# A change to a kernel

A Trainium2 kernel in raw Bass. Each change is traced through the code before it is run; then its result is given, and at the end why.

## The inputs

From the reference program:

~~~python
D_MODEL = 1024
BATCH = 1
SEQ = 256
DEPTH = 2
CHUNK = 64
Q_BLOCK = 128
D_MIX = D_MODEL
N_GROUPS = 4
GROUP_WIDTH = D_MIX // N_GROUPS
HEAD_DIM = 64
GROUP_HEADS = GROUP_WIDTH // HEAD_DIM
MLA_Q_LORA = D_MODEL // 4
MLA_KV_LORA = D_MODEL // 8
MLA_NOPE = HEAD_DIM
MLA_ROPE = HEAD_DIM // 2
MLA_V = HEAD_DIM
ROPE_BASE = 10000.0
DIFF_QK = HEAD_DIM // 2
IDX_HEADS = 8
IDX_DIM = 32
TOPK_MAX = 256
CONV_WIDTH = 3
NUM_BUCKETS = 32
MAX_DISTANCE = 128
N_BIAS_HEADS = 2 * GROUP_HEADS + GROUP_HEADS
NORM_EPS = 1e-6
NEG = -1e30
IN_COLS = sum(w for _, w in IN_SPLITS)
GRID_W = 64
CTX_LEN = 256
WIN_H = 8
WIN_W = 16
HD_A = 64
H_A = D_MODEL // 2 // HD_A
H_B = 4
DV_B = D_MODEL // 2 // H_B
DK_B = DV_B // 2
MLSTM_CHUNK = 64
HD_C = 128
H_C = D_MODEL // HD_C
KV_C = max(H_C // 4, 1)
ROPE_THETA = 10000.0
N_EXPERTS = 16
EXP_PER_GROUP = N_EXPERTS // N_GROUPS
TOP_K = 2
D_FF_EXPERT = D_MODEL // 2
N_EVEN = (DEPTH + 1) // 2
N_ODD = DEPTH // 2
D_MIX_2 = H_A * HD_A + H_B * DV_B
def setup_inputs(seed=0):
    out = dict(first_inputs(seed))
    for name, value in second_inputs(seed + 1).items():
        if name != "x":
            out[name + "_2"] = value
    return out
def setup_inputs(seed=0):
    import zlib
    import numpy as np
    out = dict(_drawn_inputs(seed))
    spreads = {}
    factors = {'mla_qa_g': 4.393,
     'mla_kva_g': 2.927,
     'na_q_norm_g_2': 4.927,
     'na_k_norm_g_2': 8.0,
     'na_rpb_2': 64.0,
     'gqa_q_norm_g_2': 8.0,
     'gqa_k_norm_g_2': 7.853}
    for name, (base, spread) in spreads.items():
        noise = np.random.default_rng([zlib.crc32(name.encode()), seed]).standard_normal(out[name].shape)
        drawn = base * np.exp(spread * noise) if base else spread * noise
        out[name] = __import__('jax').numpy.asarray(drawn.astype(out[name].dtype))
    for name, factor in factors.items():
        out[name] = (out[name] * factor).astype(out[name].dtype)
    return out
~~~

## The kernel

This version passes the check below. Parts that the changes do not touch are left out, as marked.

~~~python
import math
from contextlib import ExitStack
import numpy as np
import concourse.bass as bass
from concourse import mybir
F32 = mybir.dt.float32
ALU = mybir.AluOpType
ACT = mybir.ActivationFunctionType
AX = mybir.AxisListType.X
P = 128
D = 1024
KC = D // P
S = 256
# ... lines 14 to 17 left out
NEG = -1e30
# ... lines 19 to 27 left out
NBUCKET, MAXDIST = 32, 128
GRID = 64
ROWS = S // GRID
WIN = 16
NAH = 8
EXPERTS = 16
# ... lines 34 to 45 left out
CAP = [96, 64]
# ... lines 47 to 55 left out
         (96, 32, 32, 0, 896, 128), (96, 32, 64, 128, 768, 256)]],
       [[(0, 64, 0, 0, 0, 256), (64, 64, 0, 0, 512, 256)],
        [(0, 64, 0, 0, 256, 256), (64, 64, 0, 0, 768, 256)]]]
# ... lines 59 to 65 stand in the diff
CONST_W = _o
ROW, _o = {}, 0
for _n, _w in (("norm_g", 16), ("final_g", 8), ("mix_g", 16), ("ffn_g", 16), ("c", 8), ("c_ctx", 8), ("qa_g", 4),
# ... lines 69 to 74 left out
INPUTS = ["x", "norm_g", "w_in", "mla_qa_g", "mla_w_uq", "mla_kva_g", "mla_w_ukv", "diff_lambda", "diff_subln_g",
          "conv_w", "w_out", "rel_bias", "final_g", "c_2", "ctx_2", "c_ctx_2", "ada_w_2", "ada_b_2",
          "norm_mix_g_2", "norm_ffn_g_2", "even_w_in_2", "even_w_out_2", "na_q_norm_g_2", "na_k_norm_g_2",
          "na_rpb_2", "mlstm_gate_b_2", "mlstm_norm_g_2", "odd_w_in_2", "odd_w_out_2", "gqa_q_norm_g_2",
# ... lines 79 to 81 left out
def constants():
    t = np.zeros((P, CONST_W), np.float32)
    def put(name, a):
        lo, hi = CONST[name]
# ... lines 86 to 92 stand in the diff
    put("slot", np.tile(np.arange(1, P + 1), (P, 1)))
    for l, c in enumerate(CAP):
        put(f"base{l}", np.tile(np.arange(EXPERTS) * c, (P, 1)))
        put(f"over{l}", np.tile(EXPERTS * c - c + np.arange(EXPERTS) * (P - c), (P, 1)))
    r1 = np.zeros((P, P))
# ... lines 98 to 102 left out
    put("rot1", r1)
    r2 = np.zeros((P, P))
# ... lines 105 to 107 left out
    put("rot2", r2)
    put("halves", (i[:, None] // 64 == i[None, :] // 64))
    put("ones", np.ones((P, P)))
    put("late", 1e30 * (i[:, None] > i[None, :]))
    put("early", 1e30 * (i[:, None] < i[None, :]))
    diag = np.where((i[:, None] < 64) & (i[None, :] >= 64), NEG, 0.0)
    put("chunk", np.concatenate([diag, np.zeros((P, P)), diag], 1))
    pos = np.arange(S, dtype=np.float32)
    inv = (np.float32(10000.0) ** (-np.arange(16, dtype=np.float32) / np.float32(16))).astype(np.float32)
    ang = (pos[None, :] * inv[i % 16][:, None]).astype(np.float32)
    put("cos1", np.cos(ang))
    put("sin1", np.sin(ang))
    inv = (np.float32(10000.0) ** (-np.arange(32, dtype=np.float32) / np.float32(32))).astype(np.float32)
    at = np.stack([(np.arange(S) // GRID), (np.arange(S) % GRID)]).astype(np.float32)
    f = i // 2
    ang = (at[f // 32] * inv[f % 32][:, None]).astype(np.float32)
    put("cos2", np.cos(ang))
    put("sin2", np.sin(ang))
    rel = np.arange(3 * P) - (2 * P - 1)
    nb = NBUCKET // 2
    me = nb // 2
    n = np.abs(rel)
# ... lines 130 to 136 stand in the diff
    put("outside", np.where((c >= start[:, None]) & (c < start[:, None] + WIN), 0.0, -NEG))
    return t
def build(nc, dr, const_d, out_d, bias_d, rpb_d, ada_d, most_d, xrow_d, yrow_d):
    with ExitStack() as ctx:
        def sb(name, shape):
            return ctx.enter_context(nc.sbuf_tensor(name, shape, F32))
        def sem(name):
            return ctx.enter_context(nc.semaphore(name))
        ring = sb("ring", [P, RING, SLOT])
        x_t = sb("x_t", [P, KC, T2])
        h_t = sb("h_t", [P, KC * T2])
        const = sb("const", [P, CONST_W])
        rows_a = sb("rows_a", [P, P])
        rows_b = sb("rows_b", [P, P])
        vec = sb("vec", [P, ROWS_A])
        ada_b = sb("ada_b", [P, ADA_ROWS])
        cond = sb("cond", [P, KC, 32])
        ada_out = sb("ada_out", [P, 2, 512])
        mod = sb("mod", [P, DEPTH, 6 * KC, 2])
        gain = sb("gain", [P, DEPTH, 2, 2, KC])
        na_gq = sb("na_gq", [P, 1])
        lam_in = sb("lam_in", [P, DEPTH * 4 * 32])
        lam_sum = sb("lam_sum", [P, DEPTH * 2])
# ... lines 160 to 166 stand in the diff
        root = sb("root", [P, 2, T2])
        sub_g = sb("sub_g", [P, DEPTH])
        rstd = sb("rstd", [P, T2])
        both_probs = sb("both_probs", [P, 2 * 2 * 512])
        probs = both_probs[:, 0:1024].rearrange("p (u k) -> p u k", u=2)
        probs_t = both_probs[:, 1024:2048].rearrange("p (u k) -> p u k", u=2)
        negmax = sb("negmax", [P, 4, 4])
        total = sb("total", [P, 4, 4])
        inv = sb("inv", [P, 4, 4])
        ARENA = 20400
        arena = sb("arena", [P, ARENA])
        def phase():
            at = [0]
            def take(*shape):
                n = int(np.prod(shape))
                lo = at[0]
                at[0] += n
                assert at[0] <= ARENA, at[0]
                v = arena[:, lo:lo + n]
                if len(shape) == 2:
                    v = v.rearrange("p (a b) -> p a b", a=shape[0])
                if len(shape) == 3:
                    v = v.rearrange("p (a b c) -> p a b c", a=shape[0], b=shape[1])
                return v
            return take
        def tile_of(d, i):
            return d[bass.ds(i * P, P), :]
        def first_of(d, l, e):
            return d[bass.ds(e * CAP[l], CAP[l]), :]
        def cst(name, rows=P):
            lo, hi = CONST[name]
            return const[0:rows, lo:hi]
        ident = cst("ident")
        t1 = phase()
        bias1 = t1(12, S)
# ... lines 202 to 210 left out
        shifted = t1(12 * S)
# ... lines 212 to 237 left out
        near = t2(NAH, 6 * GRID)
# ... lines 239 to 241 left out
        near_raw = arena[:, ARENA - NAH * 6 * GRID:ARENA]
# ... lines 243 to 266 left out
        head_total = sb("head_total", [P, 4, HEADS])
        head_inv = sb("head_inv", [P, 4, HEADS])
# ... lines 269 to 310 left out
        warm = sb("warm", [P, 16])
        FAM = ("proj", "score", "turn", "outp")
        bank = {f: [ctx.enter_context(nc.psum_tensor(f"ps_{f}{i}", [P, 512], F32)) for i in range(2)] for f in FAM}
        filled = {f: sem(f"{f}_filled") for f in FAM}
        drained = {f: sem(f"{f}_drained") for f in FAM}
        ring_loaded = [sem(f"ring_loaded{i}") for i in range(RING)]
        tokens_loaded = sem("tokens_loaded")
        setup_loaded = sem("setup_loaded")
        later_loaded = sem("later_loaded")
# ... lines 320 to 327 stand in the diff
        vector_step = sem("vector_step")
        scalar_step = sem("scalar_step")
# ... lines 330 to 338 left out
        krot_ready = sem("krot_ready")
        qrot_ready = sem("qrot_ready")
# ... lines 341 to 346 stand in the diff
        probs_scaled = sem("probs_scaled")
        y_ready = sem("y_ready")
# ... lines 349 to 358 left out
        near_ready = sem("near_ready")
# ... lines 360 to 458 left out
        BLOCKS = [(kind, e, half) for kind, e in steps_of for half in range(2)]
# ... lines 460 to 491 left out
        mark = {}
# ... lines 493 to 523 left out
        for half in (0, 64):
# ... lines 525 to 541 left out
        def _(pe):
            use = {f: 0 for f in FAM}
            slot = [0]
            def claim(f):
                k = use[f]
                use[f] += 1
                if k >= 2:
                    pe.wait_ge(drained[f], k - 1)
                return bank[f][k % 2]
# ... lines 551 to 557 left out
            def got(f, k):
                pe.wait_ge(drained[f], k)
            def chain(out, pairs, ready=None):
                for i, (w, a) in enumerate(pairs):
                    if ready:
                        ready(i)
                    last = pe.matmul(out, w, a, start=(i == 0), stop=(i == len(pairs) - 1))
                return last
# ... lines 566 to 719 left out
            for l in range(DEPTH):
# ... lines 721 to 723 left out
                chain(b[:, 0:S], [(ckv[:, k, 0:P], h1[:, k, :]) for k in range(KC)]).then_inc(filled["proj"], 1)
# ... lines 725 to 739 left out
                got("proj", k_ckv)
                b = claim("outp")
                pe.matmul(b[:, 0:S], cst("rot1"), ckv_kr[:, 1, :], start=True, stop=True).then_inc(filled["outp"], 1)
# ... lines 743 to 749 left out
                chain(b[:, 0:S], [(cst("ones"), lora_sq[:, k, :]) for k in range(2)])
                chain(b[:, S:2 * S], [(cst("ones"), lora_sq[:, 2, :])]).then_inc(filled["proj"], 1)
                mark["lora", l] = use["proj"]
                feature_major(h1, S)
                got("proj", k_idx)
# ... lines 755 to 757 left out
                for t in range(NB):
                    kn = (t + 1) * P
                    for g in range(4):
                        b = claim("score")
                        rows = slice(32 * g, 32 * g + 32)
                        for j in range(2):
                            last = pe.matmul(b[:, j * kn:(j + 1) * kn], qidx_t[rows, j, t * P:(t + 1) * P],
                                             kidx_t[rows, 0:kn], start=True, stop=True)
                        last.then_inc(filled["score"], 1)
                        for c in (2 * g, 2 * g + 1):
                            last = pe.matmul(keys[:, t * S:(t + 1) * S], w[:, c, t * P:(t + 1) * P], h1[:, c, :],
# ... lines 769 to 780 stand in the diff
                buf = weights()
                wn, wr = slot_view(buf, 2, 256), slot_view(buf, 2, P, 512)
                b = claim("proj")
                for c in range(2):
                    last = chain(b[:, c * S:(c + 1) * S],
# ... lines 786 to 788 left out
                chain(b[:, 0:S], [(wr[:, k, :], cq_t[:, k, :]) for k in range(2)]).then_inc(filled["proj"], 1)
# ... lines 790 to 794 left out
                for c in range(2):
                    last = chain(b[:, c * S:(c + 1) * S], [(w[:, 0, c * P:(c + 1) * P], ckv_kr[:, 0, :])])
                last.then_inc(filled["proj"], 1)
                b = claim("proj")
                for t in range(NB):
                    last = chain(b[:, t * S:(t + 1) * S], [(ckv_kr[:, 0, t * P:(t + 1) * P], w[:, 1, :])])
                last.then_inc(filled["proj"], 1)
                done_with("proj")
                got("proj", k_qr)
                mark["qr", l] = k_qr
                b = claim("outp")
                pe.matmul(b[:, 0:S], cst("rot1"), qr_raw, start=True, stop=True).then_inc(filled["outp"], 1)
# ... lines 807 to 815 left out
                def half_slot(name, c):
# ... lines 817 to 820 left out
                    last = chain(halves["b"][:, c * S:(c + 1) * S],
# ... lines 822 to 864 left out
                for h in range(HEADS):
                    def scores(h=h):
                        if h == 0:
                            got("proj", mark["c_v", l])
# ... lines 869 to 872 left out
                def subln():
                    pe.wait_ge(o_sq_ready, l + 1)
                    b = claim("proj")
                    chain(b[:, :], [(cst("halves"), o_sq)]).then_inc(filled["proj"], 1)
# ... lines 877 to 880 left out
                got("outp", use["outp"])
                def slot_out(w):
                    b = claim("outp")
                    for c in range(2):
                        last = chain(b[:, c * S:(c + 1) * S],
# ... lines 886 to 910 left out
                last = quarter_sum(b[:, 0:S], final_sq[:, c, :], c)
            last.then_inc(filled["proj"], 1)
# ... lines 913 to 922 stand in the diff
                head_n[0] += 1
                pe.wait_ge(head_sq_ready, head_n[0])
                b = claim("proj")
                chain(b[:, :], [(cst(sel), buf[:, (head_n[0] - 1) % 2, :])]).then_inc(filled["proj"], 1)
                mark["head", head_n[0]] = use["proj"]
            for c in range(8):
# ... lines 929 to 932 left out
                chain(b[:, :], [(w[:, k, cc:cc + P], h2[:, k, :]) for k in range(KC)], ready if c == 0 else None
                      ).then_inc(filled["proj"], 1)
                if c % 2 == 1:
# ... lines 936 to 945 stand in the diff
            head_sums("halves", head_sq)
            token_major(h2, 4)
# ... lines 948 to 958 left out
            for c in range(2):
                b = claim("proj")
                chain(b[:, :], [(w[:, k, c * P:(c + 1) * P], h2[:, k, :]) for k in range(KC)]).then_inc(filled["proj"], 1)
                if c == 0:
                    got("outp", mark["gate_strips"])
                    b = claim("outp")
                    for t in range(4):
                        last = pe.matmul(b[:, 16 * t:16 * t + 16], root[:, 0, t * P:(t + 1) * P], cst("quarters"),
                                         start=True, stop=True)
# ... lines 968 to 974 stand in the diff
                b = claim("proj")
                for t in range(4):
                    last = pe.matmul(b[0:36, t * P:(t + 1) * P], g[:, t, :], ident, start=True, stop=True)
                last.then_inc(filled["proj"], 1)
            mark["rows"] = use["proj"]
            def pair_scores(h2_, kind):
                banks = [claim("score") for _ in range(2)]
                for half in range(2):
                    for m in range(2):
                        p = slice(64 * m, 64 * m + 64)
                        if kind < NB:
                            q = nq_t[p, h2_, S + kind * P:S + (kind + 1) * P]
# ... lines 987 to 1002 left out
            def pair_values(i):
                h2_, kind = i // 3, i % 3
                u = pair_base + 2 * i
                got("turn", mark["turn", u + 1])
                b = claim("outp")
                for t in range(1 if kind < NB else NB):
                    n = 4 if kind < NB else NB
# ... lines 1010 to 1276 left out
            def experts(l):
# ... lines 1278 to 1327 left out
                chain(b[:, ne:2 * ne], [(cst("ones"), chosen)]).then_inc(filled["score"], 1)
# ... lines 1329 to 1401 left out
                                last = strips(bank["outp"][(o0 + q) % 2], OUT[l][q], act_of(k),
                                              lambda w0, wn: w[:, (k % 2) * D + w0:(k % 2) * D + w0 + wn], k == 0, k == 3)
# ... lines 1404 to 1451 left out
            def turn_pairs(c):
# ... lines 1453 to 1455 left out
                chain(b[:, :], [(cst("rot2"), raw[:, c % 2, :])]).then_inc(filled["outp"], 1)
            for c in range(6):
                if c < 4:
                    feature_major(h2, S, S, ready if c == 0 else None)
                else:
# ... lines 1461 to 1465 left out
                    chain(b[:, :], [(w[:, k, cc:cc + P], h2[:, k, :]) for k in range(KC)]).then_inc(filled["proj"], 1)
# ... lines 1467 to 1487 left out
            for h in range(8):
                for t in range(NB):
                    def scores(h=h, t=t):
                        b = claim("score")
                        chain(b[:, :], [(gq_t[:, h, t * P:(t + 1) * P], gk_t[:, h // 4, :])]).then_inc(filled["score"], 1)
# ... lines 1493 to 1510 left out
        def _(act):
            use = {f: 0 for f in FAM}
            steps = [0]
            def take(f):
                k = use[f]
                use[f] += 1
                act.wait_ge(filled[f], k + 1)
                return bank[f][k % 2]
# ... lines 1519 to 1522 left out
            def evac(out, func=ACT.Copy, n=512, **kw):
                b = take("proj")
                src = b[:, 0:n]
                if len(out.shape) == 3:
                    src = src.rearrange("p (a b) -> p a b", a=out.shape[1])
                act.activation(out, src, func, **kw).then_inc(drained["proj"], 1)
# ... lines 1529 to 1554 left out
            def softmax(regions, maps=1, sign=1.0):
# ... lines 1556 to 1559 left out
                for m in range(maps):
                    b = take("score")
# ... lines 1562 to 1564 left out
                    for r, (lo, hi) in enumerate(regions):
                        q = 2 * m + r
                        ins = act.activation(dst[:, lo:hi], b[:, lo:hi], ACT.Exp, scale=sign, bias=negmax[:, u % 2, q:q + 1],
# ... lines 1568 to 1570 left out
            def modulation_out(f="proj"):
# ... lines 1572 to 1575 left out
                act.activation(ada_out[:, k % 2, :], take(f)[:, :], ACT.Copy).then_inc(drained[f], 1)
# ... lines 1577 to 1579 left out
            for l in range(DEPTH):
# ... lines 1581 to 1589 left out
                evac(cq_t)
                evac(ckv_kr[:, 0, :], n=S)
# ... lines 1592 to 1594 left out
                b = take("proj")
# ... lines 1596 to 1601 left out
                evac(qidx_t)
                if l == 0:
                    later_setup()
                b = take("proj")
                act.activation(root[:, 0, 0:S], b[:, 0:S], ACT.Sqrt, scale=1.0 / 256, bias=EPS)
                act.activation(root[:, 0, S:2 * S], b[:, S:2 * S], ACT.Sqrt, scale=1.0 / 128, bias=EPS
                               ).then_inc(drained["proj"], 1)
                evac(bq_t, scale=DIFF_SCALE)
                for j in range(8):
                    n = 2 * P if j < 4 else 4 * P
                    k = idx_n[0]
                    idx_n[0] += 1
                    b = take("score")
                    if k >= 2:
                        act.wait_ge(relu_used, k - 1)
# ... lines 1617 to 1624 stand in the diff
                evac(qr_raw, n=S, scale=MLA_SCALE)
                evac(kn_t)
                evac(v_a)
                evac(gates[1], ACT.Silu)
                modulation_out()
                evac(gates[2], ACT.Silu)
                evac(gates[3], ACT.Silu)
                def side_out(name):
# ... lines 1633 to 1638 left out
                    elif name == "c_q":
                        evac(sq_t, scale=DSA_SCALE)
                    else:
                        evac({"c_k": sk_t, "c_v": v_c, "d_b": conv_b, "d_c": conv_c, "d_h": conv_h}[name])
                warm_up(ACT.Exp)
                two = [(0, P), (P, 3 * P)]
                for i in range(3 * HEADS):
# ... lines 1646 to 1652 left out
                    if i == 2 * HEADS - 1:
                        evac(root[:, 0, :], ACT.Sqrt, scale=1.0 / 64, bias=EPS)
# ... lines 1655 to 1662 left out
            def context_shift(lo, hi):
                for c in range(lo, hi):
                    act.wait_ge(ctx_normed, c + 1)
                    v = h2[:, c, 0:S]
                    act.activation(v, v, ACT.Identity, scale=gain[:, 0, 0, 1, c:c + 1], bias=mod[:, 0, c, 1:2])
            squares(h1, 0, S, lambda q: (drained["outp"], mark["heads", DEPTH - 1]))
            evac(root[:, 1, 0:S], n=S)
            final_square(0)
            evac(root[:, 0, 0:S], ACT.Sqrt, S, scale=1.0 / D, bias=EPS)
# ... lines 1672 to 1676 left out
            evac(root[:, 1, 0:S], n=S)
            evac(root[:, 0, 0:S], ACT.Sqrt, S, scale=1.0 / D, bias=EPS * EPS)
            evac(root[:, 1, S:T2], n=S)
            context_shift(4, KC)
            xn = [0]
            def shift(h, l, which, n, at=0):
                for i, s in enumerate((1, 0) if n == T2 else (0,), at):
                    for c in range(KC):
# ... lines 1685 to 1687 left out
                        ins = act.activation(v, v, ACT.Identity, scale=gain[:, l, which, s, c:c + 1],
                                             bias=mod[:, l, 24 * which + c, s:s + 1])
# ... lines 1690 to 1728 left out
            act.activation(g_soft, g_soft, ACT.Ln, bias=1.0).then_inc(gate_soft_ready, 1)
# ... lines 1730 to 1735 left out
            def pair_softmax(regions):
                for m in range(2):
# ... lines 1738 to 1744 left out
                    for r, (lo, hi) in enumerate(regions):
                        ins = act.activation(pair_probs[u % 4][:, lo:hi], b[:, lo:hi], ACT.Exp, scale=-1.0,
                                             bias=negmax[:, u % 4, r:r + 1], accum_out=total[:, u % 4, r:r + 1])
# ... lines 1748 to 1775 left out
            def weights(i):
# ... lines 1777 to 1782 left out
                for j, lo, hi in RANGES[d]:
                    act.activation(wgt[:, j, lo * P:hi * P], most_of(i)[:, lo * P:hi * P], ACT.Exp, scale=-1.0,
                                   bias=col[:, j, 0, r:r + 1])
# ... lines 1786 to 1820 left out
            act.activation(head_inv[:, :, :].rearrange("p t h -> p (t h)"), head_total[:, :, :].rearrange("p t h -> p (t h)"),
                           ACT.Sqrt, scale=1.0 / P, bias=EPS).then_inc(hacc_root, 1)
# ... lines 1823 to 1872 left out
            def experts(l, wait):
# ... lines 1874 to 1907 left out
                def rows_out(e, first=False):
# ... lines 1909 to 1915 left out
                    rows = first_of(yrow_d, l, e)
                    if l == 0:
                        act.dma_start(rows[:, 0:768], y_rows[0:96, 0:768]).then_inc(y_stored, 16)
                        act.dma_start(rows[:, 768:D].rearrange("(i s) d -> s i d", i=3),
                                      y_rows[96:128, 0:768].rearrange("s (i d) -> s i d", i=3)).then_inc(y_stored, 16)
                    else:
                        act.dma_start(rows[:, 0:512], y_rows[0:64, 0:512]).then_inc(y_stored, 16)
                        act.dma_start(rows[:, 512:D], y_rows[64:128, 0:512]).then_inc(y_stored, 16)
# ... lines 1924 to 1943 left out
            def stream_shift(s):
                t0 = S * (1 - s)
                for c in range(KC):
# ... lines 1947 to 1949 left out
                    act.activation(v, v, ACT.Identity, scale=gain[:, 1, 0, s, c:c + 1], bias=mod[:, 1, c, s:s + 1]
# ... lines 1951 to 1955 left out
            for c in range(6):
# ... lines 1957 to 1959 left out
                b = take("proj")
# ... lines 1961 to 1968 left out
            evac(gv[:, 0:2, :])
            head_root(13, P)
            evac(gv[:, 2:4, :])
# ... lines 1972 to 1977 left out
        def _(dve):
            use = {f: 0 for f in FAM}
            steps = [0]
            def take(f):
                k = use[f]
                use[f] += 1
                dve.wait_ge(filled[f], k + 1)
                return bank[f][k % 2]
# ... lines 1986 to 1989 left out
            def turn_copy(out, n=512, rows=P):
                b = take("turn")
                src = b[0:rows, 0:n]
                if len(out.shape) == 3:
                    src = src.rearrange("p (a b) -> p a b", a=out.shape[1])
# ... lines 1995 to 2001 stand in the diff
                for c in range(0, KC, 2):
                    b = take("turn")
# ... lines 2004 to 2008 left out
            def later_setup():
# ... lines 2010 to 2020 left out
                for l in range(DEPTH):
                    step(dve.scalar_tensor_tensor(out=neg_lam[:, l:l + 1], in0=lam_exp[:, 2 * l + 1:2 * l + 2],
                                                  scalar=-LAMBDA_INIT[l], in1=lam_exp[:, 2 * l:2 * l + 1],
                                                  op0=ALU.add, op1=ALU.subtract))
# ... lines 2025 to 2047 left out
            def modulation(l):
                b = take("outp")
                bias = ada_b[:, l * 6 * KC:(l + 1) * 6 * KC].unsqueeze(1).to_broadcast([P, 2, 6 * KC])
                dve.tensor_tensor(mod[:, l, :, :].rearrange("p j s -> p s j"),
                                  b[:, 0:12 * KC].rearrange("p (s j) -> p s j", s=2), bias, ALU.add
# ... lines 2053 to 2062 left out
            def attention(units, extra=None, pairs=False):
                n = len(units)
                base = unit[0]
                for i in range(n + 2):
# ... lines 2067 to 2111 left out
                    if i >= 2 and (i % 2 or not pairs):
                        units[i - 2][3](take("outp")).then_inc(drained["outp"], 1)
                unit[0] += n
            def rotate(dst, src, b, ready):
                step(dve.tensor_tensor(dst, src, cst("cos1"), ALU.mult))
                dve.tensor_tensor(rstd[:, 0:S], b[:, 0:S], cst("sin1"), ALU.mult).then_inc(drained["outp"], 1)
# ... lines 2118 to 2120 left out
            for l in range(DEPTH):
# ... lines 2122 to 2127 left out
                b = take("outp")
                rotate(krot, ckv_kr[:, 1, :], b, krot_ready)
                b = take("outp")
# ... lines 2131 to 2142 left out
                for t in range(NB):
                    kn = (t + 1) * P
                    lo = 0 if t == 0 else P
                    for g in range(4):
                        idx_n += 1
                        dve.wait_ge(drained["score"], mark["score0", l] + idx_n - 8 * l)
                        for j in range(2):
                            first = g == 0 and j == 0
                            ins = dve.scalar_tensor_tensor(out=index[:, lo:lo + kn],
                                                           in0=relu[:, (idx_n - 1) % 2, j * kn:(j + 1) * kn],
                                                           scalar=widx[:, t, g + 4 * j:g + 4 * j + 1],
                                                           in1=cst("chunk")[:, lo:lo + kn] if first else index[:, lo:lo + kn],
# ... lines 2155 to 2162 left out
                        step(dve.max(taken, index[:, lo:hi]))
                        step(dve.match_replace(index[:, lo:hi], taken, index[:, lo:hi], GONE))
                dve.tensor_scalar(unsel, index, -2e38, NEG, ALU.is_gt, ALU.mult).then_inc(unsel_ready, 1)
# ... lines 2166 to 2174 stand in the diff
                        dve.wait_ge(drained["proj"], mark["d_h", l])
                        step(dve.tensor_tensor(conv_c, conv_c, conv_h, ALU.mult))
                    if part < 2:
# ... lines 2178 to 2193 left out
                def band(h):
                    return lambda m, r: (bias1[:, 2 * h + m, (P if r == 0 else 0):S], -1.0)
# ... lines 2196 to 2198 left out
                units += [(two, 1, 3, gated(0, h, 0), None, table(cst("chunk"))) for h in range(HEADS)]
# ... lines 2200 to 2219 left out
                dve.wait_ge(bias1_ready, 1)
                dve.wait_ge(barred_ready, l + 1)
                attention(units, (range(HEADS, 3 * HEADS), apart), True)
                for c in range(0, KC, 2):
                    b = take("outp")
# ... lines 2225 to 2250 left out
            def head_rstd(i):
                dve.wait_ge(drained["proj"], mark["head", i + 1])
# ... lines 2253 to 2264 stand in the diff
                t = nq_t if c < 4 else nk_t
# ... lines 2266 to 2274 stand in the diff
                              gate_b[:, :].unsqueeze(1).to_broadcast([P, 4, 16]), ALU.add).then_inc(drained["outp"], 1)
            step(dve.memset(g_in, 0.0))
# ... lines 2277 to 2283 left out
            step(dve.scalar_tensor_tensor(out=g_abs, in0=g_raw, scalar=0.0, in1=g_soft, op0=ALU.min, op1=ALU.subtract))
# ... lines 2285 to 2290 left out
            def scans(part):
                if part == 0:
                    dve.wait_ge(drained["proj"], mark["rows"])
# ... lines 2294 to 2302 left out
                elif part == 4:
                    step(dve.tensor_tensor(c_row, i_row, s_row, ALU.subtract))
                elif part == 5:
                    step(dve.tensor_tensor_scan(m_row[fw, :], c_row[fw, :], c_row[fw, :], NEG, ALU.max, ALU.max))
                elif part == 6:
                    step(dve.tensor_tensor_scan(m_row[bw, 0:S][:, ::-1], c_row[bw, 0:S][:, ::-1], c_row[bw, 0:S][:, ::-1],
                                                NEG, ALU.max, ALU.max))
# ... lines 2310 to 2313 left out
                    dve.tensor_tensor(s_row, s_row, m_row, ALU.add).then_inc(scan_ready, 1)
            def near_rows(h, t):
# ... lines 2316 to 2321 stand in the diff
                if i < PAIRS:
                    for m in range(2):
                        u = pair_base + 2 * i + m
                        b = take("score")
                        mark["score", u] = use["score"]
                        if kind < NB:
                            s = b[:, :].rearrange("p (a b) -> p a b", a=2)
                            dve.tensor_tensor_reduce(out=s, in0=s, in1=near_rows(2 * h2_ + m, kind), scale=1.0, scalar=-GONE,
# ... lines 2330 to 2338 left out
                if i >= 2:
                    at = slice(S + (i - 2) % 3 * P, S + ((i - 2) % 3 + 1) * P) if (i - 2) % 3 < NB else slice(0, S)
                    n = at.stop - at.start
                    dve.tensor_copy(nq_t[:, (i - 2) // 3, at], take("outp")[:, 0:n]).then_inc(drained["outp"], 1)
                if i < PAIRS:
                    nr = 1 if kind < NB else 2
# ... lines 2345 to 2365 left out
            def outputs(i):
# ... lines 2367 to 2369 left out
                for i0 in (0, 2):
                    b = take(f)
# ... lines 2372 to 2391 left out
            def scaled(h):
                v = hacc[:, :, h * P:(h + 1) * P]
                dve.tensor_tensor(v, v, head_inv[:, :, h:h + 1].to_broadcast([P, 4, P]), ALU.mult).then_inc(hacc_scaled, 1)
# ... lines 2395 to 2417 left out
            for c in range(KC):
                add_gated(take("outp"), c, 0, 2 * KC, BOTH).then_inc(drained["outp"], 1)
# ... lines 2420 to 2443 left out
                        dve.tensor_tensor(y_rows[:, cols], b[:, 0:256], gate_half[:, cols], ALU.mult).then_inc(drained["outp"], 1)
# ... lines 2445 to 2500 left out
            def experts(l):
# ... lines 2502 to 2519 left out
                rank = cst("rank")
# ... lines 2521 to 2647 left out
            def add_mixed(i):
                t = TOKEN_BLOCKS[i]
                lo, s = t * P, 0 if t >= NB else 1
                for c in range(0, KC, 4):
                    b = take("turn")
# ... lines 2653 to 2670 left out
            cos2 = cst("cos2").unsqueeze(1).to_broadcast([P, 2, S])
            sin2 = cst("sin2").unsqueeze(1).to_broadcast([P, 2, S])
            for c in range(6):
                dve.wait_ge(drained["proj"], mark["raw", c])
                b = take("outp")
# ... lines 2676 to 2679 left out
                    dve.tensor_tensor(two_v(rs), two_v(b[:, :]), sin2, ALU.mult).then_inc(drained["outp"], 1)
# ... lines 2681 to 2683 left out
                else:
                    lat = slice(S, T2)
                    dve.tensor_tensor(rs[:, lat], b[:, lat], cst("sin2"), ALU.mult).then_inc(drained["outp"], 1)
                    dve.wait_ge(drained["outp"], use["outp"])
                    step(dve.tensor_tensor(r[:, lat], r[:, lat], cst("cos2"), ALU.mult))
# ... lines 2689 to 2698 left out
            for c in range(0, KC, 2):
                b = take("outp")
# ... lines 2701 to 2705 left out
            experts(1)
        @block.gpsimd
        def _(pool):
# ... lines 2709 to 2716 stand in the diff
                    i = k % 12
                    for s in range(2):
                        pool.dma_start(ada_d[k // 12, s, :, i * 512:(i + 1) * 512], ada_out[s:P:32, k % 2, :]
                                       ).then_inc(ada_stored[k % 2], 16)
            def modulation_back(l):
                for i in range(2):
                    pool.wait_ge(ada_stored[i], 32 * 6 * (l + 1))
# ... lines 2724 to 2735 stand in the diff
                pool.wait_ge(bias1_ready, 1)
                for h in range(HEADS):
                    pool.tensor_tensor(barred[:, h, 0:P], unsel[:, 0:P], bias1[:, 8 + h, P:S], ALU.add)
                    ins = pool.tensor_tensor(barred[:, h, P:3 * P], unsel[:, P:3 * P], bias1[:, 8 + h, :], ALU.add)
# ... lines 2740 to 2759 stand in the diff
            pool.dma_start(first, zeros[0:CAP[0], :].unsqueeze(1).to_broadcast([CAP[0], EXPERTS, D])).then_inc(zeroed, 16)
            modulation_rows(12 + GAP_MODS, 18)
# ... lines 2762 to 2771 left out
            def triangle(i):
                if i >= 2:
                    pool.wait_ge(wgt_ready, i - 1)
                tri = cst("early" if i % 2 else "late").unsqueeze(1).to_broadcast([P, 4, P])
# ... lines 2776 to 2788 left out
            for l in range(DEPTH):
# ... lines 2790 to 2803 left out
                for t in range(nb):
                    for c in range(2):
                        pool.indirect_dma_start(xrow_d, bass.IndirectOffsetOnAxis(ap=row_of[:, c, t:t + 1], axis=0),
# ... lines 2807 to 2813 left out
                else:
                    for e in range(3, EXPERTS):
                        pool.wait_ge(filled["turn"], mark["rows", e - 1])
                        pool.dma_start(x_rows[0:CAP[l], :], first_of(xrow_d, l, e)).then_inc(x_loaded, 16)
                with pool.If(pool.value_load(most_i[0:1, l:l + 1], min_val=0, max_val=n) > CAP[l]):
                    pool.wait_ge(filled["turn"], m["turn"] + 2 * EXPERTS if l == 0 else mark["rows", EXPERTS - 1])
# ... lines 2820 to 2824 left out
                    if l == 1:
                        rows = yrow_d[0:EXPERTS * CAP[l] + more * P, :]
# ... lines 2827 to 2845 left out
        def _(sp):
# ... lines 2847 to 2854 left out
            def weights_load(l, c, e, dst, done):
# ... lines 2856 to 2864 left out
                rows = 2 if c < 4 else 1
# ... lines 2866 to 2872 left out
            def block_load(n, i):
                kind, e, half = BLOCKS[i]
# ... lines 2875 to 2959 left out
def kernel(**inputs):
# ... lines 2961 to 2964 left out
    arrays = {f"in_{n}": np.ascontiguousarray(inputs[n]) for n in INPUTS}
    arrays["const_table"] = table
    aps = {k: nc.dram_tensor(k, a.shape, mybir.dt.from_np(a.dtype), kind="ExternalInput").ap()
# ... lines 2968 to 2974 stand in the diff
    build(nc, {n: aps[f"in_{n}"] for n in INPUTS}, aps["const_table"], out, bias, rpb, ada, most, *rows)
    r = run(nc, [arrays], core_ids=[0])
    return r.results[0]["out_0"]
~~~

## The check

Each version is built for the chip and then run in the instruction-level simulator with its race detector on. The run must end, and the outputs must be finite and agree with the reference within bounds. A version can fail by a data race, a semaphore race, a deadlock, NaN or inf, wrong values, a read of memory that it has not written, or a refusal by the build. The simulator fills memory that was never written with NaN and refuses most reads of bytes that still belong to an earlier tile. The race detector takes semaphore waits and drains, with what follows from them, as order. Queue order serves between TensorE's matmuls and transposes, except in the row-tile case below; on another engine it does not order a compute instruction's write after an earlier compute instruction's read, whatever the distance. It also counts as data races, when nothing orders them, two engines on one PSUM bank and 32-partition quadrant, reads included; two matmuls from different row tiles of one tiling mode into one bank and quadrant; and two Pool instructions in which different Q7 cores both read or both write the same 16 partitions, the cores being counted from each operand's start partition. A wait on an engine's compute instruction covers its earlier compute instructions. Most reads of SBUF or PSUM bytes last written under another tensor's name are refused, padding included.

## Change 1, to the kernel above

~~~diff
--- before.py
+++ after.py
@@ -59,7 +59,7 @@
 CONST, _o = {}, 0
 for _n, _w in (("ident", P), ("rot1", P), ("rot2", P), ("halves", P), ("share", 1), ("ones", P), ("late", P), ("early", P),
                ("chunk", 3 * P), ("cos1", S), ("sin1", S), ("cos2", S), ("sin2", S), ("bucket", 3 * P),
-               ("rank", EXPERTS), ("flip", P), ("before", P), ("base0", EXPERTS), ("base1", EXPERTS),
+               ("rank", EXPERTS), ("before", P), ("base0", EXPERTS), ("base1", EXPERTS),
                ("over0", EXPERTS), ("over1", EXPERTS), ("quarters", EXPERTS), ("slot", P), ("outside", GRID)):
     CONST[_n] = (_o, _o + _w)
     _o += _w
@@ -86,7 +86,6 @@
         t[:a.shape[0], lo:hi] = a
     i = np.arange(P)
     put("ident", np.eye(P))
-    put("flip", np.eye(P)[::-1])
     put("before", (i[:, None] < i[None, :]))
     put("quarters", (i[:, None] % 32 == np.arange(EXPERTS)[None, :]))
     put("share", np.full((P, 1), 1 / 32))
@@ -130,7 +129,7 @@
     nf = np.maximum(n, me).astype(np.float32)
     large = me + (np.log(nf / np.float32(me)) / np.float32(math.log(MAXDIST / me)) * np.float32(nb - me)).astype(np.int32)
     bucket = np.where(rel > 0, nb, 0) + np.where(n < me, n, np.minimum(large, nb - 1))
-    put("bucket", np.arange(NBUCKET)[:, None] == bucket[None, :])
+    put("bucket", np.arange(NBUCKET)[:, None] == bucket[None, ::-1])
     put("rank", np.tile(EXPERTS - np.arange(EXPERTS), (P, 1)))
     start = np.clip(i % GRID - WIN // 2, 0, GRID - WIN)
     c = np.arange(GRID)[None, :]
@@ -160,7 +159,7 @@
         lam_exp = sb("lam_exp", [P, DEPTH * 2])
         neg_lam = sb("neg_lam", [P, DEPTH])
         rel_tab = sb("rel_tab", [32, 12])
-        rpb_pad = sb("rpb_pad", [2 * NAH * 6, 2 * GRID])
+        rpb_pad = sb("rpb_pad", [NAH * 15, 2 * GRID])
         gate_b = sb("gate_b", [P, 16])
         router_b = sb("router_b", [P, EXPERTS])
         router_w = sb("router_w", [P, KC, 32])
@@ -320,8 +319,8 @@
         router_zeroed = sem("router_zeroed")
         bias_row_stored = sem("bias_row_stored")
         bias_loaded = sem("bias_loaded")
-        rpb_zeroed = sem("rpb_zeroed")
-        rpb_cleared = sem("rpb_cleared")
+        rpb_loaded = sem("rpb_loaded")
+        rpb_turned = sem("rpb_turned")
         rpb_stored = sem("rpb_stored")
         near_loaded = sem("near_loaded")
         out_stored = sem("out_stored")
@@ -341,6 +340,7 @@
         relu_used = sem("relu_used")
         unsel_ready = sem("unsel_ready")
         barred_ready = sem("barred_ready")
+        bias1_turned = sem("bias1_turned")
         bias1_ready = sem("bias1_ready")
         rel_row_ready = sem("rel_row_ready")
         max_ready = sem("max_ready")
@@ -769,12 +769,6 @@
                                              start=(c == 0), stop=(c == KC - 1))
                 last.then_inc(filled["proj"], 1)
                 done_with("proj")
-                if l == 0:
-                    pe.wait_ge(bias_loaded, 16)
-                    for h in range(0, 12, 2):
-                        b = claim("proj")
-                        chain(b[:, :], [(cst("flip"), shifted[:, h * S:(h + 2) * S])]).then_inc(filled["proj"], 1)
-                    mark["bias"] = use["proj"]
                 token_major(h1, NB)
                 feature_major(h1, S)
                 pe.wait_ge(lora_ready, l + 1)
@@ -913,10 +907,6 @@
             for _ in range(2):
                 modulation("score")
             sum_quarters(S, S)
-            def mirrored(i):
-                b = claim("outp")
-                chain(b[:, :], [(cst("flip"), near_raw[:, 512 * i:512 * i + 512])]).then_inc(filled["outp"], 1)
-                mark["window"] = use["outp"]
             ready = mixer_input()
             head_n = [0]
             def head_sums(sel, buf):
@@ -936,10 +926,6 @@
                     done_with("proj")
                 if c >= 1:
                     head_sums("halves", head_sq)
-                if c == 1:
-                    pe.wait_ge(near_loaded, 32)
-                if 1 <= c <= 6:
-                    mirrored(c - 1)
                 if c in (1, 3):
                     modulation("score")
             token_major(h2, 4)
@@ -968,7 +954,6 @@
                     last.then_inc(filled["outp"], 1)
             done_with("proj")
             pe.wait_ge(head_ready, 8)
-            got("outp", mark["window"])
             got("proj", k_nv)
             pe.wait_ge(gate_ready, 1)
             for g in (g_in, g_lf):
@@ -1617,8 +1602,7 @@
                     act.activation(relu[:, k % 2, 0:n], b[:, 0:n], ACT.Relu).then_inc(drained["score"], 1)
                 evac(bk_t)
                 if l == 0:
-                    for h in range(0, 12, 2):
-                        evac(bias1[:, h:h + 2, :])
+                    act.wait_ge(bias1_turned, 1)
                 evac(v_b)
                 evac(gates[0], ACT.Silu)
                 evac(qn_t, scale=MLA_SCALE)
@@ -1995,7 +1979,6 @@
                 return dve.tensor_copy(out, src).then_inc(drained["turn"], 1)
             def col_of(name, j=0):
                 return vec[:, ROW[name] + j:ROW[name] + j + 1]
-            dve.memset(rpb_pad[:, :], 0.0).then_inc(rpb_zeroed, 1)
             dve.memset(cond[:, :, :], 0.0).then_inc(cond_zeroed, 1)
             dve.memset(router_w[:, :, :], 0.0).then_inc(router_zeroed, 1)
             def x_turned(s):
@@ -2166,9 +2149,6 @@
                 b = take("outp")
                 dve.wait_ge(drained["proj"], mark["qr", l])
                 rotate(qrot, qr_raw, b, qrot_ready)
-                if l == 0:
-                    dve.wait_ge(drained["proj"], mark["bias"])
-                    dve.memset(bias1[0:64, :, 3 * 64:4 * 64], NEG).then_inc(bias1_ready, 1)
                 dve.wait_ge(drained["proj"], mark["gates", l])
                 def conv(part):
                     if part == 0:
@@ -2253,12 +2233,6 @@
                 if i:
                     dve.wait_ge(head_ready, i)
                 step(dve.reciprocal(rstd[:, :], root[:, i % 2, :]))
-            outside = cst("outside").unsqueeze(1).to_broadcast([P, 8, GRID])
-            def windowed(i):
-                b = take("outp")
-                near_u = near.rearrange("p h (u c) -> p (h u) c", u=6)[:, 8 * i:8 * i + 8, :]
-                dve.tensor_tensor(near_u, outside, b[:, :].rearrange("p (u c) -> p u c", u=8), ALU.subtract
-                                  ).then_inc(drained["outp"], 1)
             step(dve.memset(no_bias, 0.0))
             for c in range(8):
                 head_rstd(c)
@@ -2266,9 +2240,6 @@
                 dve.scalar_tensor_tensor(out=t[:, c % 4, :], in0=t[:, c % 4, :],
                                          scalar=na_gq[:, 0:1] if c < 4 else col_of("na_k"), in1=rstd[:, :],
                                          op0=ALU.mult, op1=ALU.mult).then_inc(head_ready, 1)
-                if c < 6:
-                    windowed(c)
-                    dve.wait_ge(drained["outp"], use["outp"])
             use["outp"] += 1
             b = take("outp")
             dve.tensor_tensor(g_raw, b[:, 0:64].rearrange("p (t g) -> p t g", t=4),
@@ -2316,6 +2287,7 @@
                 at = S + h * 6 * GRID + (2 - 2 * t) * GRID
                 return bass.AP(no_bias.tensor, no_bias.offset, [list(no_bias.ap[0]), [at, 2], [1, S]])
             use["score"] += GAP_MODS
+            dve.wait_ge(near_ready, 1)
             pair_base = unit[0]
             for i in range(PAIRS + 2):
                 h2_, kind = i // 3, i % 3
@@ -2709,8 +2681,14 @@
             pool.wait_ge(drained["proj"], mark["rel_row"])
             pool.dma_start(bias_d, rel_row).then_inc(bias_row_stored, 16)
             pool.wait_ge(bias_row_stored, 16)
-            rows = bass.AP(bias_d.tensor, 0, [[1, P], [3 * P, 12], [1, S]])
-            pool.dma_start(shifted.rearrange("p (h k) -> p h k", h=12), rows).then_inc(bias_loaded, 16)
+            rows = bass.AP(bias_d.tensor, 1, [[1, P], [3 * P, 12], [1, S]])
+            backwards = shifted.rearrange("p (h k) -> p h k", h=12)
+            pool.dma_start(backwards, rows).then_inc(bias_loaded, 16)
+            pool.dma_start(rpb_pad[:, 0:31], dr["na_rpb_2"][0].rearrange("h r c -> (h r) c")).then_inc(rpb_loaded, 16)
+            pool.wait_ge(bias_loaded, 16)
+            pool.tensor_copy(bias1, backwards[:, :, ::-1]).then_inc(bias1_turned, 1)
+            pool.wait_ge(bias1_turned, 1)
+            pool.memset(bias1[0:64, :, 3 * 64:4 * 64], NEG).then_inc(bias1_ready, 1)
             def modulation_rows(lo, hi):
                 for k in range(lo, hi):
                     pool.wait_ge(*mark["ada", k])
@@ -2724,12 +2702,13 @@
                 for s in range(2):
                     pool.dma_start(ada_in[s * 6 * KC:(s + 1) * 6 * KC, l, :, :],
                                    ada_d[l, s].rearrange("q (j p) -> j q p", p=P)).then_inc(ada_loaded[l], 16)
-            pool.wait_ge(rpb_zeroed, 1)
-            pool.dma_start(rpb_d, rpb_pad[:, :]).then_inc(rpb_cleared, 16)
-            pool.wait_ge(rpb_cleared, 16)
-            for half in range(2):
-                pool.dma_start(rpb_d.rearrange("(g h u) c -> g h u c", g=2, h=NAH)[half, :, :, 48:79],
-                               dr["na_rpb_2"][0][:, 5 - half:11 - half, :]).then_inc(rpb_stored, 16)
+            pool.wait_ge(rpb_loaded, 16)
+            pool.tensor_copy(rpb_pad[:, 48:79], rpb_pad[:, 0:31][:, ::-1]).then_inc(rpb_turned, 1)
+            pool.wait_ge(rpb_turned, 1)
+            pool.memset(rpb_pad[:, 0:48], 0.0)
+            pool.memset(rpb_pad[:, 79:2 * GRID], 0.0).then_inc(rpb_turned, 1)
+            pool.wait_ge(rpb_turned, 2)
+            pool.dma_start(rpb_d, rpb_pad[:, :]).then_inc(rpb_stored, 16)
             for l in range(DEPTH):
                 modulation_rows(6 * l, 6 * l + 1)
                 pool.wait_ge(unsel_ready, l + 1)
@@ -2740,20 +2719,25 @@
                 ins.then_inc(barred_ready, 1)
                 modulation_rows(6 * l + 1, 6 * l + 6)
             modulation_back(0)
-            pool.wait_ge(rpb_stored, 32)
+            pool.wait_ge(rpb_stored, 16)
             pool.wait_ge(y_ready, DEPTH)
             pool.wait_ge(drained["outp"], mark["attention", DEPTH - 1])
             for half in range(2):
-                rows = bass.AP(rpb_d.tensor, half * NAH * 6 * 2 * GRID, [[1, GRID], [2 * GRID, NAH * 6], [1, GRID]])
-                pool.dma_start(near_raw[GRID * (1 - half):GRID * (2 - half), :].rearrange("p (u c) -> p u c", c=GRID), rows
-                               ).then_inc(near_loaded, 16)
+                for h in range(NAH):
+                    rows = bass.AP(rpb_d.tensor, (15 * h + 5 - half) * 2 * GRID, [[1, GRID], [2 * GRID, 6], [1, GRID]])
+                    pool.dma_start(near_raw[GRID * half:GRID * (half + 1), 6 * GRID * h:6 * GRID * (h + 1)]
+                                   .rearrange("p (u c) -> p u c", c=GRID), rows).then_inc(near_loaded, 16)
             pool.wait_ge(ctx_rstd_ready, 1)
             for c in range(KC):
                 if c == KC // 2:
                     pool.wait_ge(filled["outp"], mark["x_slots"][3])
                 pool.tensor_tensor(h2[:, c, 0:S], x_t[:, c, 0:S], rstd[:, S:T2], ALU.mult).then_inc(ctx_normed, 1)
+            pool.wait_ge(near_loaded, 32 * NAH)
+            pool.tensor_tensor(near.rearrange("p h (u c) -> p (h u) c", u=6),
+                               cst("outside").unsqueeze(1).to_broadcast([P, NAH * 6, GRID]),
+                               near_raw.rearrange("p (u c) -> p u c", c=GRID)[:, :, ::-1], ALU.subtract).then_inc(near_ready, 1)
             modulation_rows(12, 12 + GAP_MODS)
-            pool.wait_ge(filled["outp"], mark["window"])
+            pool.wait_ge(near_ready, 1)
             pool.memset(zeros, 0.0).then_inc(zeros_ready, 1)
             pool.wait_ge(zeros_ready, 1)
             first = xrow_d[0:FIRST, :].rearrange("(e r) d -> r e d", e=EXPERTS)
@@ -2968,7 +2952,7 @@
            for k, a in arrays.items()}
     out = nc.dram_tensor("out_0", (1, S, D), F32, kind="ExternalOutput").ap()
     bias = nc.dram_tensor("bias_rows", (12, 3 * P), F32, kind="Internal").ap()
-    rpb = nc.dram_tensor("rpb_rows", (2 * NAH * 6, 2 * GRID), F32, kind="Internal").ap()
+    rpb = nc.dram_tensor("rpb_rows", (NAH * 15, 2 * GRID), F32, kind="Internal").ap()
     ada = nc.dram_tensor("modulation_parts", (DEPTH, 2, 4, 6 * D), F32, kind="Internal").ap()
     most = nc.dram_tensor("most_rows", (2 * HEADS, T2), F32, kind="Internal").ap()
     rows = [nc.dram_tensor(n, (EXPERTS * CAP[0] + max(MORE) * P, D), F32, kind="Internal").ap() for n in ("expert_in", "expert_out")]
~~~

### Trace

1. Hunks in order.
- `CONST` loses `flip`, and its `put` goes.
- The bucket one-hot table is column-reversed.
- `rpb_pad` becomes [120, 128].
- Semaphores `rpb_loaded`, `rpb_turned` and `bias1_turned` replace `rpb_zeroed` and `rpb_cleared`.
- PE loses six `proj` claims (bias) and six `outp` claims (`mirrored`), with the waits on `bias_loaded`, `near_loaded` and `mark["window"]`.
- ACT loses six evacuations and gains `act.wait_ge(bias1_turned, 1)`.
- DVE loses the pad memset, the `bias1` memset and `windowed`, and gains `dve.wait_ge(near_ready, 1)`.
- Pool gains the reversed copies, the memsets and the `near` subtraction. The rpb DMAs and `near_raw` DMAs change.
- DRAM `rpb_rows` becomes (120, 128).

2. Bias values. Before, `bias1[p,h,k] = shifted[127-p,h,k]`, with `shifted[q,h,k] = row[q+k]`, which gives row[127-p+k]. Now the stored row is R[j] = row[383-j]. The load from offset 1 gives `backwards[p,h,k] = R[1+p+k]`, and the copy takes k to 255-k, so `bias1 = R[256+p-k] = row[127-p+k]`. At p=0, k=0 this is R[256] = row[127]. At p=127, k=255 it is R[128] = row[255]. Both match the old values. The largest source index is 1+127+255 = 383. For h=11 this is 11*384+383 = 4607, the last element of 12*384, so the load stays inside.

3. Does a remaining reader of the bucket table want the old order? The printed path is `rel_row` to `bias_d` to `shifted` only. The matmul that forms `rel_row` contracts over buckets, so reversing columns reverses only the row. No other reader is printed.

4. Window values. Before, for p<64, `near_raw[127-p]` with half=0 gave the row 5+u of head h at padded column 63-p+c. Minus 48 this is rpb column 15+c-p. Now pad[48+j] = rpb[30-j], `near_raw[p,h,u,c] = pad[15h+5+u, p+c]`, and the reversed view takes pad[p+63-c], so j = p+15-c and the column is 15+c-p. Same. For half=1 the old block was rows 4+u on final partitions 64..127. The new index 15h+5-1+u goes to `GRID * half` = 64..127. Same. Columns off the 31 are zero in both forms. The largest row is 105+5+5 = 115, below 120, and the largest column is 126, below 128.

5. Pad preparation. The DMA fills columns 0:31 on 120 partitions (8*15). `pool.wait_ge(rpb_loaded, 16)` precedes the copy 0:31 to 48:79, which is disjoint. Can the memset of 0:48 overtake the copy's read? `pool.wait_ge(rpb_turned, 1)` stands between. The two memsets write disjoint columns, each core its own partitions. The wait for 2 covers both, and 0:48, 48:79 and 79:128 make every byte defined before `rpb_d` is stored. The `near_raw` loads come after `pool.wait_ge(rpb_stored, 16)`, one DMA's full count.

6. Pool order on `bias1`. The copy increments `bias1_turned`; the wait on it precedes the memset of [0:64], which overlaps the copy's output. The memset increments `bias1_ready`, awaited by Pool before `barred` and by DVE before `attention`. The copy reads `shifted` after `bias_loaded` 16. The `rpb_pad` load has its own semaphore, so it cannot meet that wait.

7. Who may overwrite `shifted` while Pool reads it? The old guard was PE's reads before ACT's bias evacuations, hence before `evac(v_b)`. The new `act.wait_ge(bias1_turned, 1)` stands at the same place, so ACT writes and anything waiting on later `proj` drains are still behind. DVE's old wait on `mark["bias"]` precedes a wait on `mark["gates", l]`, whose drains come after ACT's wait. `bias1` itself is now written earlier than before; whether setup data shares the arena's first 3072 columns lies in omitted lines.

8. Bank counts. `proj`: PE drops 6 claims and ACT 6 evacuations. `outp`: PE drops 6 and DVE 6 takes. Both are even, so parity of banks `k % 2` stays. DVE's `use["outp"] += 1` skips the gate strips, still one claim. Marks are recorded from `use`, so they shrink along. Any ACT constant for skipped `outp` claims is in an omitted line. No printed use of `mark["bias"]` or `mark["window"]` remains.

9. `near_loaded`: 2 halves times 8 heads times 16 = 256, and the wait is 32*8 = 256. The total cannot be met with one DMA outstanding. Each head's destination is 384 columns, h=7 ending at 3072, the width of `near_raw`. Source [64,6,64] equals destination [64,6,64].

10. The `near` subtraction runs on Pool with SBUF operands only: `outside` broadcast to [P,48,64], `near_raw` reversed in its last dim, and `near` as 48 by 64. The operand order, outside minus raw, is kept. A step of -1 element is an ordinary free-dimension step, the partition coming from dim 0, as the Trainium skill's SBUF page requires. The bias copy has the same kind of operand.

11. Reads of `near`: `near_rows` reaches through `no_bias` into `near` on DVE. `dve.wait_ge(near_ready, 1)` stands before the pair loop. `no_bias` is memset by DVE under `step` beforehand. `zeros` overlays `near_raw` by the old guard's evidence, and the new `pool.wait_ge(near_ready, 1)` precedes its memset.

12. Is `near` written too early? Before, DVE wrote it after the second block of queries began. Now Pool writes it after `y_ready`, the last attention drain, `ctx_rstd_ready` and `filled["outp"]` at `x_slots[3]`. The final normalisation of the first part may still run. If `final_sq` or another late buffer lay under `near`, this would race. The layout lines of t1 and t2 are left out, so no collision can be shown.

13. Is `near_raw` read too late? ACT evacuations after c=6 were formerly ordered through PE. Now only DVE's pair loop and Pool's zeros wait. A token-major buffer under the last 3072 columns would race, and its address is also left out. The earlier `zeros` memset had no printed guard against such a buffer beyond the window reads, which suggests the tail is kept apart for Pool.

14. Deadlock? ACT waits for Pool's bias copy, which needs only `rel_row` drained and DMAs, all ahead of ACT's wait. Pool's `near` step needs its own DMAs and conditions it already waited for. `modulation_rows(12, ...)` still follows. DVE's `near_ready` wait needs `ctx_rstd_ready`, given earlier by DVE. No cycle.

15. Weighing: values, counts, ranges and the printed orders agree. The remaining doubt is arena overlap under the earlier `near` and `bias1` writes, which would be a data race. The riskiest new access is Pool's read of `near_raw` and write of `near`, closed towards its consumers by `dve.wait_ge(near_ready, 1)` and `pool.wait_ge(near_ready, 1)`. The forecast is a pass.

Verdict before the run: it passes the check (chance of passing: 70 in 100).

### Result

The version passed the check. It also gave the right result on a Trainium2 chip.

## Why change 1 passed

A near version failed with a data race:

~~~text
RaceCondition: Single-core race (core 0)
WRITE(arena) without proper synchronization with prior op READ(arena) which is Pool instruction #8, but this WRITE is only synchronized with Pool instructions through #4.
Prior Instruction I-9839 :  PL TensorCopy wait:S[bias_loaded]>=16 out=[dt.float32@arena_set:[[20400, 128], [1, 3072]]] in=[dt.float32@arena_set+11791:[[20400, 128], [256, 12], [-1, 256]]]  update:S[bias1_turned]++1
Current Instruction I-6069 : ACT Activation wait:S[proj_filled]>=11 out=[dt.float32@arena_set+13584:[[20400, 128], [1, 512]]] in=[dt.float32@ps_proj0_set:[[512, 128], [1, 512]], 0, 1, 0] func=ActivationFunctionType.Copy  update:S[proj_drained]++1
~~~

From that version to this one:

~~~diff
--- before.py
+++ after.py
@@ -1602,4 +1602,6 @@
                     act.activation(relu[:, k % 2, 0:n], b[:, 0:n], ACT.Relu).then_inc(drained["score"], 1)
                 evac(bk_t)
+                if l == 0:
+                    act.wait_ge(bias1_turned, 1)
                 evac(v_b)
                 evac(gates[0], ACT.Silu)
~~~

The easiest place to break was the lifetime of `shifted`. Pool now reads it in `pool.tensor_copy(bias1, backwards[:, :, ::-1])`, while ACT later reuses the same arena columns. The line that keeps this right is `act.wait_ge(bias1_turned, 1)`, between `evac(bk_t)` and `evac(v_b)`.

The near version lacks only that wait. Its message names the Pool TensorCopy as reader. The source starts at 11791 and steps -1 over 256, so the buffer begins at 11791 - 255 = 11536 and ends before 11536 + 3072 = 14608. The ACT Copy writes 13584 to 14095, inside that range, after a wait on `proj_filled` alone. That count says nothing of Pool's copy. The message names no tile; the write is likely `evac(v_b)`, the first evacuation after the missing wait.

In the kernel before the change, PE read `shifted` in the flip matmuls. ACT's six `evac(bias1[:, h:h + 2, :])` waited for those matmuls before `evac(v_b)`, so the same write was safe.

The deciding rule comes from the check as stated and the message: a write needs a semaphore path from an earlier read on another engine.

The trace in hindsight. The forecast was right. Step 7 decided it: it found the lost guard on `shifted` and the wait that replaces it, which is what the near version's message confirms. The index work of steps 2 and 4 and the count of 256 in step 9 recompute correctly.

Several parts rested on left-out lines or a guess. Step 13 guesses that the tail is "kept apart for Pool". Step 14 says `ctx_rstd_ready` is "given earlier by DVE", but its increment is not printed. The pass settles the arena overlap doubts of steps 7, 12 and 13 for the checker; the chip run gave the right result.

To carry over. When a reader of a reused buffer moves to another engine, find the next writer of those bytes and check that its waits now lead back to the new reader, not only to the removed one.
